# A change to a kernel

A Trainium2 kernel in raw Bass. Each change is traced through the code before it is run; then its result is given, and at the end why.

## The inputs

From the reference program:

~~~python
D_MODEL = 1024
BATCH = 1
SEQ = 256
DEPTH = 2
CHUNK = 128
N_SGU_GROUPS = 8
SGU_WIDTH = D_MODEL
SGU_GROUP = SGU_WIDTH // N_SGU_GROUPS
DIFF_HEAD_DIM = 64
N_DIFF_HEADS = D_MODEL // (2 * DIFF_HEAD_DIM)
DIFF_QK_WIDTH = N_DIFF_HEADS * 2 * DIFF_HEAD_DIM
DIFF_V_WIDTH = N_DIFF_HEADS * 2 * DIFF_HEAD_DIM
Q_BLOCK = 128
ROPE_THETA = 10000.0
N_BRANCH = 2
IN_WIDTH = 2 * SGU_WIDTH + 2 * DIFF_QK_WIDTH + DIFF_V_WIDTH + N_BRANCH * D_MODEL
SPLITS = [SGU_WIDTH, 2 * SGU_WIDTH, 2 * SGU_WIDTH + DIFF_QK_WIDTH,
          2 * SGU_WIDTH + 2 * DIFF_QK_WIDTH,
          2 * SGU_WIDTH + 2 * DIFF_QK_WIDTH + DIFF_V_WIDTH]
D_FF = 2816
ALPHA = (2.0 * DEPTH) ** 0.25
BETA = (8.0 * DEPTH) ** -0.25
LN_EPS = 1e-5
CHUNK_2 = 64
HEAD_DIM = 64
NORM_EPS = 1e-6
D_RWKV = D_MODEL // 2
N_RWKV_HEADS = D_RWKV // HEAD_DIM
D_CONV = D_MODEL // 2
CONV_WIDTH = 31
LORA_DECAY = 64
LORA_ICLR = 64
LORA_GATE = 128
GN_EPS = 1e-5 * HEAD_DIM
CONV_LN_EPS = 1e-5
N_C_LAYERS = DEPTH // 2
def setup_inputs(seed=0):
    out = dict(first_inputs(seed))
    for name, value in second_inputs(seed + 1).items():
        if name != "x":
            out[name + "_2"] = value
    return out
def setup_inputs(seed=0):
    import zlib
    import numpy as np
    out = dict(_drawn_inputs(seed))
    spreads = {}
    factors = {'gate_b': 8.0,
     'sgu_ln_g': 8.0,
     'sgu_ln_b': 8.0,
     'sgu_b': 8.0,
     'diff_ln_g': 8.0,
     'a_lnx_g_2': 4.812,
     'a_lnx_b_2': 3.525,
     'b_ln_g_2': 3.396,
     'b_ln_b_2': 3.613,
     'c_q_norm_g_2': 7.673,
     'c_k_norm_g_2': 8.0}
    for name, (base, spread) in spreads.items():
        noise = np.random.default_rng([zlib.crc32(name.encode()), seed]).standard_normal(out[name].shape)
        drawn = base * np.exp(spread * noise) if base else spread * noise
        out[name] = __import__('jax').numpy.asarray(drawn.astype(out[name].dtype))
    for name, factor in factors.items():
        out[name] = (out[name] * factor).astype(out[name].dtype)
    return out
~~~

## The kernel

This version passes the check below. Parts that the changes do not touch are left out, as marked.

~~~python
import math
from contextlib import ExitStack, contextmanager
import numpy as np
import concourse.bass as bass
import concourse.mybir as mybir
P = 128
T = 256
TB = T // P
D = 1024
KT = D // P
FF = 2816
STEP = 256
# ... lines 13 to 22 left out
HD = 64
# ... lines 24 to 30 left out
CONV = 31
# ... lines 32 to 41 left out
    def so_far(self, name):
        v = self.seen.get(name, 0)
        for i, per_pass in self.loops:
            if per_pass.get(name, 0):
                v = i * per_pass[name] + v
        return v
    def count(self, name, k=1):
        self.seen[name] = self.seen.get(name, 0) + k
    def next(self, name, k=1):
        self.count(name, k)
        return self.so_far(name)
# ... lines 53 to 57 left out
        before = dict(self.seen)
# ... lines 59 to 80 left out
def program(nc, a, out):
# ... lines 82 to 91 left out
    arena = sb("arena", [P, 15360])
# ... lines 93 to 111 left out
    scale = mhalf[:, P:P + 1]
# ... lines 113 to 118 left out
    def part(at, *shape):
        n = int(np.prod(shape))
        assert at + n <= 15360
        v = arena[:, at:at + n]
        if len(shape) == 2:
            return v.rearrange("p (a b) -> p a b", a=shape[0])
        if len(shape) == 3:
            return v.rearrange("p (a b c) -> p a b c", a=shape[0], b=shape[1])
        if len(shape) == 4:
            return v.rearrange("p (a b c d) -> p a b c d", a=shape[0], b=shape[1], c=shape[2])
        return v
# ... lines 130 to 139 left out
    v_t = part(2048, TB, D)
    uv = part(0, 2, TB, D)
    qkT = part(4096, 2, DHEADS, T)
    val = part(8192, TB, D)
    sgu_gb = part(10240, 2, D)
    sgu_w = part(12288, GROUPS, P)
    sgu_wT = part(13312, GROUPS, P)
    rope1 = hid[:, :, :].rearrange("p b n -> p (b n)")
    rope2 = sil[:, :, :].rearrange("p b n -> p (b n)")
    qh, kh = ([t[:, w, :] for t in (hid, sil)] for w in range(2))
    score_banks = ((4, 5), (1, 3))
    gate = (v_t, part(10240, TB, D))
    e_t = part(12288, 2, 384)
    a_t = part(13056, 384)
    aT = part(13440, 3, P)
    att = part(13824, 64)
    o_sq = part(14000, TB, P)
    oss = part(13888, 16)
    orstd = part(13904, 16)
    sgu_bT = part(14336, GROUPS)
    cs = part(14344, 2, TB, HD)
    tri = part(14600, P)
    lam_t = part(14728, 4, HD)
    lam_c = part(14984, 4)
    laminit = part(14988, DEPTH, 2)
    dgain = part(14992, P)
    negm_f, identb_f = part(15120, P), part(15248, 64)
    negm_wide, identb = negm_f.bitcast(bf16), identb_f.bitcast(bf16)
    negm = negm_wide[:, P:T]
    names = []
    def new(*ns):
        names.extend(ns)
    new("held", "const_ld", "half", "pre_var", "pre_rstd")
    for s in range(SLOTS):
        new(f"ld{s}", f"hi{s}", f"lo{s}", f"used{s}")
    new("up", "pb", "h_silu", "h_ready", "ht_tr", "ht_hi", "ht_ready")
    new("tr", "xt_hi", "xt_ready", "x_ready", "gen0", "gen1")
    new("var", "rstd", "gains_ld", "dve", "act", "pool")
    new("sgu_ld", "v_ready", "sgw_tr", "sgw_ready", "sgu_mm", "ha_ready")
    new("rope", "rope_tr", "qk_ready")
    new("s_ready0", "s_ready1", "smax", "e_ready", "a_ready", "a_tr", "aT_ready", "o_ready", "o_out")
    new("o_sq", "hb_ready", "gate_on", "m_ready", "lam_e", "lam_s", "qh_ready", "out_st")
    new("sq", "x_new", "done", "head_var", "head_rstd", "c_ld", "sel_ready", "fsq", "fabs", "fln", "cumT_ready", "eT1_tr", "eT1_ready")
    new("mu_ld", "ab_ld", "late_ld", "q_ready", "prev0_ld", "prev1_ld", "lmix", "lora_ready", "lora_tr", "loraT_ready", "ups_mm", "za_ready")
    new("sag_ready", "g_ready", "cum_mm", "exp_ready", "tot_mm", "tot_ready", "kk_ready", "kk_sq", "k_new", "ab_ready", "rk_ready")
# ... lines 185 to 191 stand in the diff
        return bass.AP(tensor=ap.tensor, offset=ap.offset, ap=[[0, P], [1, n]])
    kq, kp = part(0, TB, RW), part(1024, TB, RW)
    k_new = part(2048, TB, RW)
    mu_lora, mu_k = part(3072, LORA), part(3328, RW)
    g_t = part(3072, TB, RW)
    kk = part(4096, TB, RW)
    sig = part(5120, TB, RW)
    beta = part(6144, TB, RW)
    conv_o = part(7168, 4, T)
    rho = part(8192, TB, RW)
    kappa = part(9216, TB, RW)
    alpha = part(10240, TB, RW)
    convw_rows = part(10240, RW)
    r_t = part(11264, TB, RW)
    glu = part(11264, TB, RW)
    rv_t = part(12288, TB, RW)
    cgate = part(12288, TB, RW)
    iclr_base, mu_r = part(13312, RW), part(13824, RW)
    decay_base = part(14336, RW)
    convw = part(14848, 4, 32)
    conv_b = part(14336, RW)
# ... lines 213 to 218 stand in the diff
    y_sq = part(9216, TB, RW)
    yflat = y[:, :, :].rearrange("p b n -> p (b n)")
    def two(t):
        return t.rearrange("p (b n) -> p b n", b=TB)
    lora_q, lora_p, lora_m = (two(yflat[:, j * 512:(j + 1) * 512]) for j in range(3))
    loraT = yflat[:, 1536:2048].rearrange("p (w t) -> p w t", w=2)
    gluT = yflat[:, 0:4 * (CONV - 1 + T)].rearrange("p (c t) -> p c t", c=4)
    conv_g = yflat[:, 1152:1152 + RW]
    lora_up = hid[:, :, :].rearrange("p b n -> p (b n)")
    gate_up = sil[:, :, :].rearrange("p b n -> p (b n)")
    lnx_g, lnx_b = lora_up, gate_up
    k_k, k_a = (nc.alloc_sbuf_tensor_at(f"row{j}", [P, RW], f32, offset=hT_at + 4 * RW * j)[:, :] for j in range(2))
    mu_v, r_k = k_k, k_a
    gflat = gains[:, :, :].rearrange("p a n -> p (a n)")
    pair_t, pair_m = gflat[:, 0:P], gflat[:, P:2 * P]
    merge_m = [pair_m] + [gflat[:, (2 + m) * P:(3 + m) * P] for m in range(6)]
    gram_m = gflat[:, 8 * P:10 * P].rearrange("p (w t) -> p w t", w=2)
    cum_in, cum_ex = gflat[:, 10 * P:11 * P], gflat[:, 11 * P:12 * P]
    tot_m = gflat[:, 12 * P:12 * P + 2]
    h_sum, h_rstd, bonus = (gflat[:, 1544 + 16 * j:1560 + 16 * j] for j in range(3))
    tot_s = gflat[:, 1592:1596]
    state = yflat[:, 0:4 * P].rearrange("p (q n) -> p q n", q=4)
    N_t, D_t, DT_t, Z_t = ([wf[s][:, g * HALF:(g + 1) * HALF].rearrange("p (a t) -> p a t", a=4) for g in range(4)]
                           for s in range(4))
    rows_T = [nc.alloc_sbuf_tensor_at(f"rows_T{b}", [P, 4, 4, P], f32, offset=xT_at + 4 * KT * T * b) for b in range(TB)]
    ROW_A, ROW_R, ROW_B, ROW_K = range(4)
    gram_bank = (1, 3, 0, 2)
    def heads(t):
        return t.rearrange("p (h n) -> p h n", n=HD)
    def per_head(t):
        return t.rearrange("p (h a) -> p h a", a=1).broadcast_to([P, RH, HD])
    def both(t):
        return t.rearrange("p (a n) -> p a n", a=1).broadcast_to([P, TB, t.shape[1]])
    def four(t):
        return t.rearrange("p (a n) -> p a n", a=1).broadcast_to([P, 4, P])
    fqkT = part(0, 2, 8, T)
    fval = part(4096, TB, D)
    fgate = part(6144, TB, D)
    fsq_k = [fgate[:, b, HALF:D] for b in range(TB)]
    sel = part(12288, FOX, P)
    fe_t = part(12288, 2, 384)
    feT = part(13056, 2, 3, P)
    fatt = [part(13824 + 16 * q, 16) for q in range(2)]
    cumh, cuml = hTh[0][0:FOX, 0, :], hTl[0][0:FOX, 0, :]
    fbias = part(14368, 1)[0:FOX, :]
# ... lines 264 to 272 left out
    def _(sp):
# ... lines 274 to 360 left out
    def _(pool):
# ... lines 362 to 427 left out
        pool.memset(kp[0:1, 0, :], 0.0).then_inc(SEM["pool"], 1)
        pool.dma_start(k_k, bcast_row(a["a_k_k_2"], RW)).then_inc(SEM["mu_ld"], 16)
        for dst, src in ((lora_up[0:64, :], a["a_decay_up_2"][0]),
                         (lora_up[64:128, :], a["a_iclr_up_2"][0])):
            pool.dma_start(dst, src).then_inc(SEM["ab_ld"], 16)
        pool.wait_ge(SEM["pool"], c.next("pool"))
        def shift(dst, src, got):
            pool.wait_ge(SEM["q_ready"], c.next("q_ready"))
            pool.dma_start(dst[1:P, :, :], src[0:P - 1, :, :]).then_inc(SEM[got], 16)
            pool.dma_start(dst[0:1, 1, :], src[P - 1:P, 0, :]).then_inc(SEM[got], 16)
        shift(lora_p, lora_q, "prev0_ld")
        for dst, src in ((gate_up, a["a_gate_up_2"][0]), (k_a, bcast_row(a["a_k_a_2"], RW)),
                         (iclr_base, bcast_row(a["a_iclr_base_2"], RW))):
            pool.dma_start(dst, src).then_inc(SEM["ab_ld"], 16)
        shift(kp, kq, "prev1_ld")
        for dst, src in ((convw_rows[0:31, :], a["b_conv_w_2"][0]), (convw_rows[31:32, :], a["b_conv_b_2"]),
                         (mu_r, bcast_row(mu[0:1, 0:RW], RW))):
            pool.dma_start(dst, src).then_inc(SEM["ab_ld"], 16)
        pool.wait_ge(SEM["kk_ready"], c.next("kk_ready"))
        pool.dma_start(mu_v, bcast_row(mu[0:1, 2 * RW:3 * RW], RW)).then_inc(SEM["late_ld"], 16)
        power(h_rstd, h_sum, 16, "head_var", "head_rstd")
        pool.wait_ge(SEM["k_new"], c.next("k_new"))
        pool.wait_ge(SEM["g_ready"], c.next("g_ready", TB))
        for dst, src in ((r_k, bcast_row(a["a_r_k_2"].rearrange("o h n -> o (h n)"), RW)),
                         (conv_g, bcast_row(a["b_ln_g_2"], RW)), (conv_b, bcast_row(a["b_ln_b_2"], RW)),
                         (lnx_g, bcast_row(a["a_lnx_g_2"], RW)), (lnx_b, bcast_row(a["a_lnx_b_2"], RW))):
            pool.dma_start(dst, src).then_inc(SEM["late_ld"], 16)
        shift(kp, kq, "prev0_ld")
        shift(kp, kq, "prev1_ld")
        def product(dst, s0, s1, op=ALU.mult):
            pool.tensor_tensor(dst, s0, s1, op).then_inc(SEM["made"], 1)
            pool.wait_ge(SEM["made"], c.next("made"))
        pool.wait_ge(SEM["ab_ld"], c.next("ab_ld", 16 * 9))
        for g in range(4):
            pool.wait_ge(SEM["gram_ready"], c.next("gram_ready"))
            pool.tensor_tensor(N_t[g], N_t[g], four(ident[:, :]), ALU.add).then_inc(SEM["n_ready"], 1)
            pool.wait_ge(SEM["n_ready"], c.next("n_ready"))
            pool.tensor_tensor(DT_t[g], N_t[g], four(pair_t), ALU.mult).then_inc(SEM["dt_ready"], 1)
        pool.wait_ge(SEM["late_ld"], c.next("late_ld", 16 * 6))
        pool.wait_ge(SEM["rk_ready"], c.next("rk_ready"))
        product(r_t, r_t, k_new)
        pool.tensor_tensor(r_t, r_t, both(r_k), ALU.mult).then_inc(SEM["rk_made"], 1)
        pool.wait_ge(SEM["bonus_done"], c.next("bonus_done"))
        for b in range(TB):
            product(heads(r_t[:, b, :]), heads(rv_t[:, b, :]), per_head(bonus[:, 8 * b:8 * b + 8]))
# ... lines 473 to 478 stand in the diff
            power(h_rstd[:, 8 * b:8 * b + 8], h_sum[:, 8 * b:8 * b + 8], 8, "head_var", "head_rstd")
        pool.wait_ge(SEM["ya_ready"], c.next("ya_ready", TB))
        two_norms(0, 3, 0, 4)
        two_norms(0, 5, 1, 0)
        loads = [(fbias, a["c_forget_bias_2"].rearrange("o d -> d o")), (ones_c, a["c_ones"][0:FOX, 0:1])]
        for w, n in enumerate(("c_q_norm_g_2", "c_k_norm_g_2")):
            for m in range(2):
                loads.append((qk_gain[m * HD:(m + 1) * HD, w:w + 1], a[n].rearrange("o d -> d o")))
        for dst, src in loads:
            pool.dma_start(dst, src).then_inc(SEM["c_ld"], 16)
        two_norms(1, 1, 1, 2)
        def head_norms():
            for b in range(TB):
                power(frs[:, b, :], fss[:, b, :], 8, "head_var", "head_rstd")
        pool.wait_ge(SEM["used5"], c.next("used5", 3))
        pool.dma_start(sel[0:FOX, :, :], a["c_sel"]).then_inc(SEM["c_ld"], 16)
        head_norms()
        head_norms()
        pool.wait_ge(SEM["c_ld"], c.next("c_ld", 16 * 7))
        copy(selr, sel[0:FOX, :, :]).then_inc(SEM["sel_ready"], 1)
        head_norms()
        head_norms()
        two_norms(1, 3, 1, 4)
        gains_load(g2[1, 5:6, :], g2[1, 5:6, :])
        for b in range(TB):
            norm(b)
    @block.scalar
    def _(act):
        c = Counts(act, SEM["held"])
        def prep(s, dmas=1):
            act.wait_ge(SEM[f"ld{s}"], c.next(f"ld{s}", 16 * dmas))
            act.wait_ge(SEM[f"used{s}"], c.so_far(f"used{s}"))
            c.count(f"used{s}")
            act.activation(wh[s], wf[s], ACT.Copy).then_inc(SEM[f"hi{s}"], 1)
        def take_x(b, banks=(6, 7)):
            for r in range(2):
                act.wait_ge(SEM["tr"], c.next("tr"))
                act.activation(xTh[:, 4 * r:4 * r + 4, b * P:(b + 1) * P],
                               bank[banks[r]][:, :].rearrange("p (k t) -> p k t", k=4), ACT.Copy).then_inc(SEM["xt_hi"], 1)
        def silu(b, bk):
            act.activation(sil[:, b, :], bank[bk][:, 0:STEP], ACT.Silu).then_inc(SEM["h_silu"], 1)
        def first_up(b, bk):
            act.wait_ge(SEM["up"], c.next("up"))
            silu(b, bk)
        def take_hidden(b, i):
            act.wait_ge(SEM["ht_tr"], c.next("ht_tr"))
            act.activation(hTh[i][:, :, b * P:(b + 1) * P],
                           bank[6][:, :].rearrange("p (k t) -> p k t", k=2)[:, :, b * P:(b + 1) * P], ACT.Copy)\
# ... lines 527 to 539 left out
        def ffn(before, after):
# ... lines 541 to 561 left out
            with c.loop(STEPS - 3, "act ffn"):
# ... lines 563 to 568 left out
                act.activation(hTh[0][:, :, :], bank[6][:, :].rearrange("p (k t) -> p k t", k=2), ACT.Copy)\
# ... lines 570 to 626 left out
        for l in range(DEPTH):
# ... lines 628 to 640 left out
            def take_panel(n):
                for b in range(TB):
                    act.wait_ge(SEM["rope_tr"], c.next("rope_tr"))
                    act.activation(qkT[:, n // 2, 4 * (n % 2):4 * (n % 2) + 4, b * P:(b + 1) * P],
                                   bank[6 + b][:, :].rearrange("p (h t) -> p h t", h=4), ACT.Copy,
                                   scale=HD ** -0.5 if n < 2 else 1.0).then_inc(SEM["qk_ready"], 1)
# ... lines 647 to 651 left out
            evac(3, 1, lambda b, t: act.activation(val[:, b, 0:HALF], t, ACT.Copy))
            take_panel(3)
            preps(1)
            evac(1, 0, lambda b, t: act.activation(val[:, b, HALF:D], t, ACT.Copy))
# ... lines 656 to 664 left out
            def take_turned():
                act.wait_ge(SEM["a_tr"], c.next("a_tr"))
                act.activation(aT, bank[6][:, 0:384].rearrange("p (k t) -> p k t", k=3), ACT.Copy).then_inc(SEM["aT_ready"], 1)
            def take_output(h):
# ... lines 669 to 674 left out
                act.activation(y[:, :, h * P:(h + 1) * P], bank[7][:, 0:T].rearrange("p (b e) -> p b e", b=TB), ACT.Copy)\
# ... lines 676 to 713 left out
        for b in range(TB):
            ins = act.activation(glu[:, b, 0:256], bank[2 * b + 1][:, 256:512], ACT.Copy)
# ... lines 716 to 725 left out
        act.activation(loraT, bank[4][:, :].rearrange("p (w t) -> p w t", w=2), ACT.Copy).then_inc(SEM["loraT_ready"], 1)
        act.wait_ge(SEM["used3"], c.so_far("used3"))
        for b in range(TB):
            act.activation(glu[:, b, 256:512], bank[2 * b + 1][:, 0:256], ACT.Copy)
            ins = act.activation(cgate[:, b, 0:256], bank[2 * b + 1][:, 256:512], ACT.Sigmoid)
        ins.then_inc(SEM["gen1"], 1)
        act.wait_ge(SEM["cw_tr"], c.next("cw_tr"))
        act.activation(convw, bank[5][:, 0:P].rearrange("p (c j) -> p c j", c=4), ACT.Copy).then_inc(SEM["cw_ready"], 1)
        prep(2)
        def lora_out(b):
            for t in (sig, beta):
                act.wait_ge(SEM["za_ready"], c.next("za_ready"))
                act.activation(t[:, b, :], t[:, b, :], ACT.Sigmoid).then_inc(SEM["sag_ready"], 1)
            act.wait_ge(SEM["ups_mm"], c.next("ups_mm", 3))
            act.activation(g_t[:, b, :], bank[4][:, :], ACT.Copy).then_inc(SEM["g_ready"], 1)
        lora_out(0)
        act.wait_ge(SEM["used0"], c.so_far("used0"))
        for b in range(TB):
            ins = act.activation(cgate[:, b, 256:512], bank[2 * b][:, 0:256], ACT.Sigmoid)
        ins.then_inc(SEM["gen0"], 1)
        lora_out(1)
        prep(3)
        for b in range(TB):
            act.wait_ge(SEM["cum_mm"], c.next("cum_mm"))
            act.activation(rho[:, b, :], bank[6 + b][:, :], ACT.Exp, scale=DECAY).then_inc(SEM["exp_ready"], 1)
            act.activation(kappa[:, b, :], bank[6 + b][:, :], ACT.Exp, scale=-DECAY).then_inc(SEM["exp_ready"], 1)
        for b in range(TB):
            act.wait_ge(SEM["cum_mm"], c.next("cum_mm"))
            act.activation(alpha[:, b, :], bank[4 + b][:, :], ACT.Exp, scale=DECAY).then_inc(SEM["exp_ready"], 1)
        prep(0)
        prep(1)
        for b in range(TB):
            act.wait_ge(SEM["glu_tr"], c.next("glu_tr"))
            act.activation(gluT[:, :, CONV - 1 + b * P:CONV - 1 + (b + 1) * P],
                           bank[6 + b][:, :].rearrange("p (c t) -> p c t", c=4), ACT.Copy).then_inc(SEM["gluT_ready"], 1)
        act.wait_ge(SEM["tot_mm"], c.next("tot_mm"))
        act.activation(tot_s, bank[4][:, 0:4], ACT.Exp, scale=DECAY).then_inc(SEM["tot_ready"], 1)
        prep(2)
        prep(3)
        def take_rows(g, w):
            act.wait_ge(SEM["rows_tr"], c.next("rows_tr"))
            q = 2 * (g % 2)
            act.activation(rows_T[g // 2][:, q:q + 2, w:4:2, :],
                           bank[4 + g][:, :].rearrange("p (q w t) -> p q w t", q=2, w=2), ACT.Copy).then_inc(SEM["rows_ready"], 1)
        def copied(dst, g, at, got, to):
            act.wait_ge(SEM[got], c.next(got))
            act.activation(dst[g], bank[at + g % 2][:, :].rearrange("p (a t) -> p a t", a=4), ACT.Copy).then_inc(SEM[to], 1)
        def taken(dst, b, bk, got, to):
            act.wait_ge(SEM[got], c.next(got))
            act.activation(dst[:, b, :], bank[bk][:, :], ACT.Copy).then_inc(SEM[to], 1)
        for g in range(4):
            take_rows(g, ROW_A)
# ... lines 778 to 788 stand in the diff
        taken(u_s, 1, 3, "u_mm", "u_ready")
        def silu_conv(b):
            act.wait_ge(SEM["conv_n"], c.next("conv_n"))
            act.activation(y_conv[:, b, :], y_conv[:, b, :], ACT.Silu).then_inc(SEM["yb_ready"], 1)
        def y_squares(b):
            act.wait_ge(SEM["yc_ready"], c.next("yc_ready"))
            act.activation(y_sq[:, b, :], y_rwkv[:, b, :], ACT.Square).then_inc(SEM["yc_sq"], 1)
        y_squares(0)
        for b in range(TB):
            silu_conv(b)
        y_squares(1)
        c.count("gen1", 3)
        c.count("gen0", 3)
        for b in range(TB):
            take_x(b)
        prep(4, 2)
        prep(5, 2)
        out_of_mixer(RMS)
        ffn(RMS, (2, RMS))
        ffn(RMS, (1, RMS))
        into_mixer(RMS)
        def norm_in(s, at, half, squares=fsq):
            act.wait_ge(SEM[f"used{s}"], c.so_far(f"used{s}"))
            for b in range(TB):
                ins = act.activation(y[:, b, half * HALF:(half + 1) * HALF], bank[2 * b + at][:, :], ACT.Copy)
            ins.then_inc(SEM[f"gen{at}"], 1)
            act.wait_ge(SEM[f"gen{at}"], c.next(f"gen{at}"))
            for b in range(TB):
                act.activation(squares[b], y[:, b, half * HALF:(half + 1) * HALF], ACT.Square).then_inc(SEM["fsq"], 1)
        def take_heads(w, half, banks=(6, 7)):
            for b in range(TB):
                act.wait_ge(SEM["rope_tr"], c.next("rope_tr"))
                act.activation(fqkT[:, w, 4 * half:4 * half + 4, b * P:(b + 1) * P],
                               bank[banks[b]][:, :].rearrange("p (h t) -> p h t", h=4), ACT.Copy, scale=qk_gain[:, w:w + 1])\
                   .then_inc(SEM["qk_ready"], 1)
        def half_x(b, r, bk):
            act.wait_ge(SEM["tr"], c.next("tr"))
            act.activation(xTh[:, 4 * r:4 * r + 4, b * P:(b + 1) * P], bank[bk][:, :].rearrange("p (k t) -> p k t", k=4), ACT.Copy)\
               .then_inc(SEM["xt_hi"], 1)
        def gates(s, half):
            act.wait_ge(SEM[f"used{s}"], c.so_far(f"used{s}"))
            for b in range(TB):
                ins = act.activation(fgate[:, b, half * HALF:(half + 1) * HALF], bank[2 * b][:, :], ACT.Sigmoid)
            ins.then_inc(SEM["gen0"], 1)
            c.count("gen0")
        def exps(h):
# ... lines 835 to 840 left out
        def take_turned():
            act.wait_ge(SEM["a_tr"], c.next("a_tr"))
            act.activation(feT[:, 0, :, :], bank[6][:, 0:384].rearrange("p (k t) -> p k t", k=3), ACT.Copy)\
# ... lines 844 to 848 left out
        act.activation(wh[4][:, 0:KT * FOX], wf[4][:, 0:KT * FOX], ACT.Copy).then_inc(SEM["hi4"], 1)
# ... lines 850 to 853 left out
        act.activation(fabs, fabs, ACT.Exp, scale=-1.0).then_inc(SEM["act"], 1)
# ... lines 855 to 857 left out
        evac(3, 0, lambda b, t: act.activation(fval[:, b, 0:HALF], t, ACT.Copy))
# ... lines 859 to 876 left out
        evac(1, 0, lambda b, t: act.activation(fval[:, b, HALF:D], t, ACT.Copy))
# ... lines 878 to 903 left out
    def _(dve):
# ... lines 905 to 935 left out
        def moments(src, b):
# ... lines 937 to 941 left out
            dve.tensor_scalar(ve[:, b:b + 1], mv[:, b, 1:2], LN_EPS, None, ALU.add).then_inc(SEM["var"], 1)
        def normalise(dst, src, gb, b, to):
            settle(dve.scalar_tensor_tensor(src[:, b, :], src[:, b, :], mv[:, b, 0:1], gb[:, 0, :], ALU.subtract, ALU.mult))
            dve.wait_ge(SEM["rstd"], c.next("rstd"))
            dve.scalar_tensor_tensor(dst[:, b, :], src[:, b, :], rstd[:, b:b + 1], gb[:, 1, :], ALU.mult, ALU.add)\
# ... lines 947 to 950 left out
        def pre_var(b):
            dve.wait_ge(SEM["sq"], c.next("sq"))
            dve.tensor_scalar(ve[:, b:b + 1], ssq[:, 2 * b:2 * b + 1], 1.0 / D, RMS_EPS, ALU.mult, ALU.add)\
# ... lines 954 to 958 left out
        class LayerNorm:
            def __init__(self, then_rms=False):
                self.then_rms, self.last, self.to_rms = then_rms, False, then_rms
            def variance(self, b):
                summed(b)
                for h in range(2):
                    at = slice(h * HALF, (h + 1) * HALF)
                    ins = dve.scalar_tensor_tensor(y[:, b, at], x[:, b, at], ALPHA, bank[2 * b + h][:, :], ALU.mult, ALU.add)
# ... lines 967 to 977 left out
        class RmsNorm:
            def __init__(self, factor, last=False):
                self.factor, self.last, self.to_rms = factor, last, not last
            def variance(self, b):
# ... lines 982 to 984 left out
                settle(dve.tensor_tensor(ssq[:, 2 * b:2 * b + 1], ssq[:, 2 * b:2 * b + 1], ssq[:, 2 * b + 1:2 * b + 2], ALU.add))
                dve.tensor_scalar(ve[:, b:b + 1], ssq[:, 2 * b:2 * b + 1], 1.0 / (D * self.factor ** 2),
                                  RMS_EPS / self.factor ** 2, ALU.mult, ALU.add).then_inc(SEM["var"], 1)
            def scaled(self, b):
# ... lines 989 to 995 left out
                dve.tensor_tensor(x[:, b, :], x[:, b, :], y[:, b, :], ALU.add).then_inc(SEM["done" if self.last else "x_new"], 1)
# ... lines 997 to 1073 left out
        for l in range(DEPTH):
# ... lines 1075 to 1093 left out
            dve.tensor_reduce(lam_c[:, 0:2], lam4[:, :, 0, :], X, ALU.add).then_inc(SEM["lam_s"], 1)
            for n in range(4):
                p, at = n % 2, 1 - n % 2
                dve.wait_ge(SEM[f"used{2 * at + 1}"], c.so_far(f"used{2 * at + 1}"))
                for b in range(TB):
# ... lines 1099 to 1112 left out
                    dve.tensor_tensor(y[:, b, p * HALF:(p + 1) * HALF], rope1, rope2, ALU.add).then_inc(SEM["rope"], 1)
# ... lines 1114 to 1123 left out
            def spatial(b):
                dve.wait_ge(SEM["sgu_mm"], c.next("sgu_mm"))
                for g in range(GROUPS):
                    at = slice(g * P, (g + 1) * P)
                    ins = dve.scalar_tensor_tensor(u_t[:, b, at], bank[4 + 2 * b + g // 4][:, (g % 4) * P:(g % 4 + 1) * P],
                                                   sgu_bT[:, g:g + 1], u_t[:, b, at], ALU.add, ALU.mult)
# ... lines 1130 to 1143 left out
            def combine():
# ... lines 1145 to 1151 left out
                dve.scalar_tensor_tensor(a_t[:, 0:P], e_t[:, 0, 0:P], att[:, 8:9], e_t[:, 1, 0:P], ALU.mult, ALU.add)
                dve.scalar_tensor_tensor(a_t[:, P:P + T], e_t[:, 0, P:P + T], att[:, 10:11], e_t[:, 1, P:P + T],
                                         ALU.mult, ALU.add).then_inc(SEM["a_ready"], 1)
            def gate_panel(n, s):
                dve.wait_ge(SEM[f"used{s}"], c.so_far(f"used{s}"))
                p = n % 2
                for b in range(TB):
                    ins = dve.tensor_tensor(gate[n // 2][:, b, p * HALF:(p + 1) * HALF], bank[2 * b][:, :],
                                            gains[:, n // 2, p * HALF:(p + 1) * HALF], ALU.add)
# ... lines 1161 to 1176 left out
            dve.tensor_scalar(oss, oss, 1.0 / P, LN_EPS, ALU.mult, ALU.add).then_inc(SEM["head_var"], 1)
# ... lines 1178 to 1199 left out
            def mixed(b):
                dve.tensor_tensor(gate[0][:, b, :], gate[0][:, b, :], gate[1][:, b, :], ALU.add).then_inc(SEM["m_ready"], 1)
# ... lines 1202 to 1232 left out
        for b in range(TB):
            ins = dve.tensor_tensor(lora_q[:, b, :], bank[2 * b + 1][:, 0:LORA], mu_lora, ALU.mult)
        ins.then_inc(SEM["q_ready"], 1)
        dve.wait_ge(SEM["q_ready"], c.next("q_ready"))
        for b in range(TB):
            ins = dve.tensor_tensor(lora_m[:, b, :], bank[2 * b + 1][:, 0:LORA], lora_q[:, b, :], ALU.subtract)
        ins.then_inc(SEM["gen1"], 1)
        def unmixed(dst, mu, at, s):
            dve.wait_ge(SEM[f"used{s}"], c.so_far(f"used{s}"))
            for b in range(TB):
                ins = dve.tensor_tensor(kq[:, b, :], bank[2 * b + at][:, :], mu, ALU.mult)
            ins.then_inc(SEM["q_ready"], 1)
            dve.wait_ge(SEM["q_ready"], c.next("q_ready"))
            for b in range(TB):
                ins = dve.tensor_tensor(dst[:, b, :], bank[2 * b + at][:, :], kq[:, b, :], ALU.subtract)
            ins.then_inc(SEM[f"gen{at}"], 1)
            dve.wait_ge(SEM[f"gen{at}"], c.so_far(f"gen{at}"))
        def mixed_in(dst, src, got):
            dve.wait_ge(SEM[got], c.next(got, 32))
            return dve.tensor_tensor(dst, dst, src, ALU.add)
        c.count("gen0")
        unmixed(k_new, mu_k, 0, 1)
        low(0)
        mixed_in(lora_m, lora_p, "prev0_ld").then_inc(SEM["lmix"], 1)
        low(1)
        settle(mixed_in(k_new, kp, "prev1_ld"))
        dve.wait_ge(SEM["mu_ld"], c.next("mu_ld", 16))
        dve.tensor_tensor(kk, k_new, both(k_k), ALU.mult).then_inc(SEM["kk_ready"], 1)
        dve.wait_ge(SEM["kk_ready"], c.next("kk_ready"))
        dve.wait_ge(SEM["kk_sq"], c.next("kk_sq", TB))
        settle(dve.tensor_reduce(h_sum, kq.rearrange("p b (h n) -> p (b h) n", n=HD), X, ALU.add))
        dve.tensor_scalar(h_sum, h_sum, 1e-24, None, ALU.max).then_inc(SEM["head_var"], 1)
        low(2)
        def lora_in(b):
            dve.wait_ge(SEM["ups_mm"], c.next("ups_mm", 2))
            c.count("ups_mm")
            dve.tensor_tensor(sig[:, b, :], bank[6][:, :], decay_base, ALU.add).then_inc(SEM["za_ready"], 1)
            dve.tensor_tensor(beta[:, b, :], bank[7][:, :], iclr_base, ALU.add).then_inc(SEM["za_ready"], 1)
        dve.wait_ge(SEM["ab_ld"], c.next("ab_ld", 16 * 9))
        lora_in(0)
        dve.wait_ge(SEM["head_rstd"], c.next("head_rstd"))
        kk_h = kk.rearrange("p b (h n) -> p (b h) n", n=HD)
        settle(dve.tensor_tensor(kk_h, kk_h, h_rstd.rearrange("p (h a) -> p h a", a=1).broadcast_to([P, 16, HD]), ALU.mult))
        lora_in(1)
        c.count("gen1", 3)
# ... lines 1278 to 1287 stand in the diff
        dve.scalar_tensor_tensor(k_new, kq, 1.0, k_new, ALU.add, ALU.mult).then_inc(SEM["k_new"], 1)
        dve.tensor_tensor(beta, kk, beta, ALU.mult).then_inc(SEM["dve"], 1)
        dve.wait_ge(SEM["dve"], c.next("dve"))
        dve.wait_ge(SEM["exp_ready"], c.next("exp_ready", 6))
        dve.scalar_tensor_tensor(alpha, kk, small_scale, alpha, ALU.mult, ALU.mult)
        settle(dve.scalar_tensor_tensor(beta, beta, -1.0, kappa, ALU.mult, ALU.mult))
        dve.tensor_tensor(kappa, k_new, kappa, ALU.mult).then_inc(SEM["ab_ready"], 1)
        low(0)
        dve.wait_ge(SEM["gluT_ready"], c.next("gluT_ready", TB))
        c.count("gen1")
        unmixed(r_t, mu_r, 1, 2)
        low(1)
        settle(mixed_in(r_t, kp, "prev0_ld"))
        dve.scalar_tensor_tensor(rho, r_t, small_scale, rho, ALU.mult, ALU.mult).then_inc(SEM["rk_ready"], 1)
        low(2)
        low(3)
        dve.wait_ge(SEM["late_ld"], c.next("late_ld", 16 * 6))
        c.count("gen0")
        unmixed(rv_t, mu_v, 0, 1)
        def masked(dst, bk, mask, got, to):
            dve.wait_ge(SEM[got], c.next(got))
            dve.tensor_tensor(dst, bank[bk][:, :].rearrange("p (a t) -> p a t", a=4), four(mask), ALU.mult).then_inc(SEM[to], 1)
        def key_grams(u):
            dve.wait_ge(SEM["gram_mm"], c.next("gram_mm"))
            dve.tensor_tensor(k_grams[u // 2][:, 2 * (u % 2):2 * (u % 2) + 2, :, :],
                              bank[4 + u % 4][:, :].rearrange("p (a w t) -> p a w t", a=2, w=2),
# ... lines 1314 to 1321 stand in the diff
                else:
                    ins = dve.scalar_tensor_tensor(conv_o[:, ct, :], gluT[:, ct, j:j + T], convw[:, ct, j:j + 1],
                                                   conv_o[:, ct, :], ALU.mult, ALU.add)
                ins.then_inc(SEM["dve"], 1)
                c.count("dve")
        for g in range(2):
            masked(N_t[g], gram_bank[g], gram_m[:, 0, :], "gram_mm", "gram_ready")
        mixed_in(rv_t, kp, "prev1_ld").then_inc(SEM["v_in"], 1)
        for g in range(2, 4):
            masked(N_t[g], gram_bank[g], gram_m[:, 0, :], "gram_mm", "gram_ready")
        low(1)
        dve.wait_ge(SEM["v_in"], c.next("v_in"))
        dve.wait_ge(SEM["cw_ready"], c.next("cw_ready"))
        for u in range(4):
            key_grams(u)
        dve.wait_ge(SEM["lo1"], c.so_far("lo1"))
        for g in range(4):
            masked(D_t[g], gram_bank[g], pair_m, "turned", "d_ready")
        for u in range(4, 8):
            key_grams(u)
        tap(0)
        for g in range(4):
            masked(b_grams[g], 4 + g, gram_m[:, 1, :], "gram_mm", "gram_ready")
        dve.wait_ge(SEM["rk_made"], c.next("rk_made"))
        dve.tensor_reduce(bonus, r_t.rearrange("p b (h n) -> p (b h) n", n=HD), X, ALU.add).then_inc(SEM["bonus_done"], 1)
        j = 1
        for m in range(1, 7):
            for g in range(4):
                masked(Z_t[g], gram_bank[g], merge_m[m], "z_mm", "zp_ready")
                for _ in range(2 if g % 2 and m < 5 else 1):
                    if j < CONV:
                        tap(j)
                        j += 1
        while j < CONV:
            tap(j)
            j += 1
        dve.wait_ge(SEM["dve"], c.so_far("dve"))
        dve.sem_inc(SEM["conv_done"], 1)
        for o in range(2):
            dve.memset(state[o * HD:(o + 1) * HD, :, (1 - o) * HD:(2 - o) * HD], 0.0)
        dve.wait_ge(SEM["s_mm"], c.next("s_mm"))
        dve.wait_ge(SEM["tot_ready"], c.next("tot_ready"))
        for o in range(2):
            f = slice(o * HD, (o + 1) * HD)
            ins = dve.scalar_tensor_tensor(state[f, :, f], bank[4][f, 0:256].rearrange("p (q n) -> p q n", q=4), 1.0 / small_scale,
                                           tot_s[f, :].rearrange("p (q a) -> p q a", a=1).broadcast_to([HD, 4, HD]), ALU.mult, ALU.mult)
        ins.then_inc(SEM["state_in"], 1)
        def centred(b):
            dve.wait_ge(SEM["y_mm"], c.next("y_mm"))
            s = h_sum[:, 8 * b:8 * b + 8]
            settle(dve.tensor_reduce(s, heads(bank[2 * b][:, :]), X, ALU.add))
            settle(dve.tensor_scalar(s, s, -1.0 / HD, None, ALU.mult))
            dve.tensor_tensor(heads(y_rwkv[:, b, :]), heads(bank[2 * b][:, :]), per_head(s), ALU.add).then_inc(SEM["yc_ready"], 1)
        def spread(b):
            dve.wait_ge(SEM["yc_sq"], c.next("yc_sq"))
            s = h_sum[:, 8 * b:8 * b + 8]
            settle(dve.tensor_reduce(s, heads(y_sq[:, b, :]), X, ALU.add))
            dve.tensor_scalar(s, s, 1.0 / HD, GN_EPS, ALU.mult, ALU.add).then_inc(SEM["head_var"], 1)
        def gated_y(b):
# ... lines 1381 to 1384 left out
            dve.tensor_tensor(t, t, r_t[:, b, :], ALU.add).then_inc(SEM["ya_ready"], 1)
        def conv_stats(b):
# ... lines 1387 to 1389 left out
            dve.tensor_scalar(ve[:, b:b + 1], mv[:, b, 1:2], LN_EPS, None, ALU.add).then_inc(SEM["var"], 1)
            settle(dve.scalar_tensor_tensor(y_conv[:, b, :], bank[6 + b][:, :], mv[:, b, 0:1], conv_g, ALU.subtract, ALU.mult))
        dve.wait_ge(SEM["post_made"], c.next("post_made"))
# ... lines 1393 to 1396 left out
        for b in range(TB):
            dve.wait_ge(SEM["rstd"], c.next("rstd"))
            dve.scalar_tensor_tensor(y_conv[:, b, :], y_conv[:, b, :], rstd[:, b:b + 1], conv_b, ALU.mult, ALU.add)\
# ... lines 1400 to 1414 left out
        def head_squares(squares=fsq):
            for b in range(TB):
                dve.wait_ge(SEM["fsq"], c.next("fsq"))
                settle(dve.tensor_reduce(fss[:, b, :], squares[b].rearrange("p (h d) -> p h d", d=HD), X, ALU.add))
                dve.tensor_scalar(fss[:, b, :], fss[:, b, :], 1.0 / HD, RMS_EPS, ALU.mult, ALU.add).then_inc(SEM["head_var"], 1)
# ... lines 1420 to 1473 left out
        dve.tensor_scalar(flog, bank[1][0:FOX, 0:T], fbias, None, ALU.add).then_inc(SEM["gen1"], 1)
# ... lines 1475 to 1478 left out
        settle(dve.tensor_tensor_scan(fabs, ones_c.broadcast_to([FOX, T]), flog, 0.0, ALU.mult, ALU.add))
# ... lines 1480 to 1545 left out
    def _(pe):
# ... lines 1547 to 1691 left out
        for l in range(DEPTH):
# ... lines 1693 to 1766 left out
            for _ in range(2):
# ... lines 1768 to 1775 left out
            for _ in range(2):
# ... lines 1777 to 1784 left out
            for _ in range(2):
# ... lines 1786 to 1792 left out
            for _ in range(2):
# ... lines 1794 to 1797 left out
            for _ in range(2):
# ... lines 1799 to 1807 left out
            for _ in range(2):
# ... lines 1809 to 1824 left out
        for ct in range(4):
            ins = pe.transpose(bank[5][:, ct * 32:(ct + 1) * 32], convw_rows[0:32, ct * P:(ct + 1) * P], ident[0:32, 0:32])
# ... lines 1827 to 1856 left out
        for b in range(TB):
            for ct in range(4):
                ins = pe.transpose(bank[6 + b][:, ct * P:(ct + 1) * P], glu[:, b, ct * P:(ct + 1) * P], ident[:, :])
# ... lines 1860 to 1929 left out
                pe.wait_ge(SEM["d_ready"], c.next("d_ready"))
                four_products(gram_bank[g], N_t[g], D_t[g], "z_mm")
            if m == 1:
                pe.wait_ge(SEM["gram_ready"], c.next("gram_ready", 4))
            for g in range(4):
                pe.wait_ge(SEM["zp_ready"], c.next("zp_ready"))
                pe.wait_ge(SEM["dt_ready"], c.so_far("dt_ready") + max(0, g - 1))
                if m < 6:
                    pe.wait_ge(SEM["d_ready"], c.so_far("d_ready") + max(0, g - 1))
                    four_products(4 + g % 2, DT_t[g], Z_t[g], "d_mm")
                four_products(6 + g % 2, Z_t[g], DT_t[g], "dt_mm")
            c.count("dt_ready", 4)
        def state_in(b, bk, q, w):
            pe.matmul(bank[bk][:, q * P:(q + 1) * P], rows_T[b][:, q, w, :], state[:, q, :], start=True, stop=False)
        def first_w(b, bk):
            for h in range(RH):
                if b and h % 2 == 0:
                    state_in(b, bk, h // 2, ROW_A)
                ins = pe.matmul(bank[bk][:, h * HD:(h + 1) * HD], k_grams[2 * b + h % 2][:, h // 2, 0, :], tokens(rv_t, b, h),
                                start=not b, stop=not b or h % 2 == 1)
            ins.then_inc(SEM["w_mm"], 1)
        def solved(b, bk):
            pe.wait_ge(SEM["w_ready"], c.next("w_ready"))
            for h in range(RH):
                ins = pe.matmul(bank[bk][:, h * HD:(h + 1) * HD], DT_t[2 * b + h % 2][:, h // 2, :], tokens(w_s, b, h),
                                start=True, stop=True)
            ins.then_inc(SEM["u_mm"], 1)
        def outputs_of(b, bk):
            for h in range(RH):
                o = bank[bk][:, h * HD:(h + 1) * HD]
                if b and h % 2 == 0:
                    state_in(b, bk, h // 2, ROW_R)
                pe.matmul(o, k_grams[2 * b + h % 2][:, h // 2, 1, :], tokens(rv_t, b, h), start=not b, stop=False)
                ins = pe.matmul(o, b_grams[2 * b + h % 2][:, h // 2, :], tokens(u_s, b, h), start=False,
                                stop=not b or h % 2 == 1)
            ins.then_inc(SEM["y_mm"], 1)
        pe.wait_ge(SEM["v_in"], c.next("v_in"))
        first_w(0, 4)
        pe.wait_ge(SEM["dt_ready"], c.so_far("dt_ready"))
        solved(0, 5)
        pe.wait_ge(SEM["u_ready"], c.next("u_ready"))
        for h in range(RH):
            o = bank[4][(h % 2) * HD:(h % 2 + 1) * HD, (h // 2) * HD:(h // 2 + 1) * HD]
            pe.matmul(o, tokens(kappa, 0, h), tokens(rv_t, 0, h), start=True, stop=False)
            ins = pe.matmul(o, tokens(beta, 0, h), tokens(u_s, 0, h), start=False, stop=True)
# ... lines 1975 to 1980 stand in the diff
            ins.then_inc(SEM["convT"], 1)
        pe.wait_ge(SEM["state_in"], c.next("state_in"))
        first_w(1, 1)
        solved(1, 3)
        pe.wait_ge(SEM["u_ready"], c.next("u_ready"))
        outputs_of(1, 2)
        pe.wait_ge(SEM["yb_ready"], c.next("yb_ready", TB))
        def second_exit(src, ready):
            turn(0, src, ready)
            for _ in range(2):
                x_in()
            free(0, False)
            for h in range(2):
                unit(h, h, 0, bank[0][:, :])
            turn(1, src, ready)
            free(1, False)
            for h in range(2):
                ins = unit(2 + h, h, 0, bank[1][:, :])
            ins.then_inc(SEM["half"], 1)
            for _ in range(2):
                x_in()
            last_blocks(y)
        second_exit(lambda b, k: (y_rwkv if k < 4 else y_conv)[:, b, (k % 4) * P:(k % 4 + 1) * P], "ya_ready")
        ffn(y, "x_ready", y)
        ffn(y, "x_ready", y)
        into_mixer(y)
        def turn_heads(half, banks=(6, 7)):
            for b in range(TB):
                pe.wait_ge(SEM["rope"], c.next("rope"))
                for q in range(4):
                    ins = pe.transpose(bank[banks[b]][:, q * P:(q + 1) * P],
                                       y[:, b, half * HALF + q * P:half * HALF + (q + 1) * P], ident[:, :])
                ins.then_inc(SEM["rope_tr"], 1)
        def heads_in():
            pe.wait_ge(SEM["qk_ready"], c.next("qk_ready", 2))
        def scores(h):
            q = h % 2
            for at, t, n in ((0, slice(0, P), P), (P, slice(P, T), T)):
                o = [bank[score_banks[q][m]][:, at:at + n] for m in range(2)]
                for m in range(2):
                    pair = selr[:, 2 * h + m, :]
                    pe.matmul(o[m], identb, negm_wide[:, T - n:T], start=True, stop=False)
                    pe.matmul(o[m], pair, cumh[:, 0:n], start=False, stop=False)
                    pe.matmul(o[m], pair, cuml[:, 0:n], start=False, stop=False)
                for m in range(2):
# ... lines 2026 to 2119 left out
        for _ in range(2):
# ... lines 2121 to 2142 left out
    before, up_to = r[:, None] < r[None, :], r[:, None] <= r[None, :]
# ... lines 2144 to 2175 left out
~~~

## The check

Each version is built for the chip and then run in the instruction-level simulator with its race detector on. The run must end, and the outputs must be finite and agree with the reference within bounds. A version can fail by a data race, a semaphore race, a deadlock, NaN or inf, wrong values, a read of memory that it has not written, or a refusal by the build. The simulator fills memory that was never written with NaN and refuses most reads of bytes that still belong to an earlier tile.

## Change 1, to the kernel above

~~~diff
--- before.py
+++ after.py
@@ -185,7 +185,7 @@
     new("cw_tr", "cw_ready", "glu_ready", "glu_tr", "gluT_ready", "conv_done", "convT", "conv_n", "yb_ready", "v_in")
     new("rows_tr", "rows_ready", "gram_mm", "gram_ready", "n_ready", "turned", "z_mm", "zp_ready", "d_mm", "d_ready", "dt_mm", "dt_ready")
     new("w_mm", "w_ready", "u_mm", "u_ready", "s_mm", "state_in", "y_mm", "yc_ready", "yc_sq", "ya_ready")
-    new("made", "rk_made", "bonus_done", "post_made")
+    new("made", "tap", "tap0", "tap_in", "rk_made", "bonus_done", "post_made")
     SEM = {n: ctx.enter_context(nc.semaphore(n)) for n in names}
     block = ctx.enter_context(nc.Block())
     def bcast_row(ap, n):
@@ -213,6 +213,7 @@
     k_grams = [part(at, 4, 2, P) for at in (0, 1024, 4096, 5120)]
     b_grams = [part(at, 4, P) for at in (10240, 10752, 8192, 8704)]
     w_s = part(13312, TB, RW)
+    tap_s = part(13312, 4, T)
     u_s = part(2048, TB, RW)
     y_rwkv = part(6144, TB, RW)
     y_conv = part(7168, TB, RW)
@@ -473,6 +474,13 @@
         product(r_t, r_t, both(lnx_b), ALU.add)
         product(r_t, r_t, g_t)
         pool.tensor_tensor(g_t, g_t, both(lnx_g), ALU.mult).then_inc(SEM["post_made"], 1)
+        pool.wait_ge(SEM["tap0"], c.next("tap0"))
+        for n in range(CONV - 1):
+            pool.wait_ge(SEM["tap_in"], c.next("tap_in"))
+            if n:
+                pool.wait_ge(SEM["tap"], c.next("tap"))
+            pool.tensor_tensor(conv_o[:, 3, :], conv_o[:, 3, :], tap_s[:, n % 4, :], ALU.add).then_inc(SEM["tap"], 1)
+        c.count("tap")
         for b in range(TB):
             norm(b)
         for b in range(TB):
@@ -778,11 +786,21 @@
         prep(1)
         for g in range(4):
             take_rows(g, ROW_R)
+        def tap(n):
+            if n >= 4:
+                act.wait_ge(SEM["tap"], c.so_far("tap") + n - 3)
+            act.activation(tap_s[:, n % 4, :], gluT[:, 3, n + 1:n + 1 + T], ACT.Copy, scale=convw[:, 3, n + 1:n + 2])\
+               .then_inc(SEM["tap_in"], 1)
+        n = 0
         for m in range(1, 7):
             for g in range(4):
                 if m < 6:
                     copied(D_t, g, 4, "d_mm", "d_ready")
                 copied(DT_t, g, 6, "dt_mm", "dt_ready")
+                for _ in range(2 if g == 3 else 1):
+                    tap(n)
+                    n += 1
+        act.wait_ge(SEM["tap"], c.next("tap", CONV - 1))
         taken(w_s, 0, 4, "w_mm", "w_ready")
         taken(u_s, 0, 5, "u_mm", "u_ready")
         taken(w_s, 1, 1, "w_mm", "w_ready")
@@ -1278,10 +1296,10 @@
         dve.wait_ge(SEM["gen1"], c.so_far("gen1"))
         c.count("gen0")
         dve.wait_ge(SEM["gen0"], c.so_far("gen0"))
+        dve.memset(gluT[:, :, 0:CONV - 1], 0.0).then_inc(SEM["dve"], 1)
+        c.count("dve")
         dve.tensor_tensor(glu, glu, cgate, ALU.mult).then_inc(SEM["glu_ready"], 1)
         c.count("glu_ready")
-        dve.memset(gluT[:, :, 0:CONV - 1], 0.0).then_inc(SEM["dve"], 1)
-        c.count("dve")
         low(3)
         dve.wait_ge(SEM["sag_ready"], c.next("sag_ready", 4))
         settle(dve.scalar_tensor_tensor(kq, beta, -1.0, both(k_a), ALU.add, ALU.mult))
@@ -1314,8 +1332,11 @@
                               gram_m.rearrange("p (a w) t -> p a w t", a=1).broadcast_to([P, 2, 2, P]), ALU.mult)\
                .then_inc(SEM["gram_ready"], 1)
         def tap(j):
-            for ct in range(4):
-                dve.wait_ge(SEM["dve"], c.so_far("dve") - 3)
+            if j == 0:
+                dve.tensor_scalar(conv_o[:, 3, :], gluT[:, 3, 0:T], convw[:, 3, 0:1], convw[:, 3, CONV:CONV + 1], ALU.mult, ALU.add)\
+                   .then_inc(SEM["tap0"], 1)
+            for ct in range(3):
+                dve.wait_ge(SEM["dve"], c.so_far("dve") - 2)
                 if j == 0:
                     ins = dve.tensor_scalar(conv_o[:, ct, :], gluT[:, ct, 0:T], convw[:, ct, 0:1], convw[:, ct, CONV:CONV + 1],
                                             ALU.mult, ALU.add)
@@ -1975,6 +1996,7 @@
         ins.then_inc(SEM["s_mm"], 1)
         outputs_of(0, 0)
         pe.wait_ge(SEM["conv_done"], c.next("conv_done"))
+        pe.wait_ge(SEM["tap"], c.next("tap", CONV - 1))
         for b in range(TB):
             for ct in range(4):
                 ins = pe.transpose(bank[6 + b][:, ct * P:(ct + 1) * P], conv_o[:, ct, b * P:(b + 1) * P], ident[:, :])
~~~

### Trace

1. The hunks, in the diff's order.
- Names: adds semaphores `tap`, `tap0`, `tap_in`.
- Layout: adds `tap_s = part(13312, 4, T)`, arena columns 13312..14335, the same columns as `w_s`.
- Pool: after `post_made`, one wait on `tap0`, then 30 adds into `conv_o[:, 3, :]`.
- ACT: 30 scaled copies of `gluT[:, 3, ...]` into `tap_s`, spread over the merge loop, then a wait for `tap` before `taken(w_s, 0, ...)`.
- DVE: the `gluT` pad memset moves above the `glu` product.
- DVE `tap(j)`: channel tile 3 gets only its j = 0 form; the loop covers tiles 0..2 and waits for `so_far - 2`.
- PE: waits for `tap` before transposing `conv_o`.

2. Trip counts. ACT runs m = 1..6, with g = 0, 1, 2 giving one tap each and g = 3 giving two: 5 per m, 30 in all, n = 0..29. Pool runs `range(CONV - 1)`, 30 trips. ACT tap n uses weight n+1 and window `n+1 : n+1+T`. For n = 0 that is weight 1 and columns 1..256. For n = 29 it is weight 30 and columns 30..285, and a `gluT` row is 30+256 = 286 wide. `tap0` uses weight 0 and bias column 31. All 31 taps of tile 3 are covered once.

3. The ring of four. Could ACT overwrite a slot that Pool has not read? For n = 4, ACT waits `tap` >= 0+4-3 = 1, and Pool's first increment comes from the add that read slot 0. For n = 17 it waits 14, the add of n = 13, same slot 1. For n = 29 it waits 26, the add of n = 25, same slot 1. ACT's `so_far("tap")` is 0 until the later `next("tap", 30)`, so the values hold.

4. Pool's chain. At n = 0 it waits `tap0` >= 1 and `tap_in` >= 1. At n = 1 it waits `tap_in` >= 2 and `tap` >= 1, so the previous in-place add has landed. At n = 29 it waits `tap_in` >= 30 and `tap` >= 29. `c.count("tap")` brings the counter to 30. Each semaphore has one incrementing engine: `tap` Pool, `tap_in` ACT, `tap0` DVE. ScalarE is a strict FIFO in the Trainium skill's PSUM page, and every `tap_in` increment sits on the producing instruction. The Pool adds are separated by completion waits, which also answers the GPSIMD page's warning about consecutive Pool instructions. No wait has two possible incrementers.

5. DVE's `dve` arithmetic. Let S increments have been issued before an instruction of tap j. With three tiles per tap, the last write of the same tile is increment S-2 (the last three are S-2, S-1, S). The wait is `so_far - 2`, exactly that one. `tap0` raises its own semaphore and leaves `dve` alone. The final `dve.wait_ge(SEM["dve"], c.so_far("dve"))` before `conv_done` covers tiles 0..2; tile 3 is covered by `tap`.

6. Who used columns 13312..14335 before ACT writes them? `iclr_base` (13312..13823) is read by `lora_in`, `mu_r` (13824..14335) by `unmixed(r_t, mu_r, 1, 2)`. Both loads belong to the nine `ab_ld` transfers that DVE waits for. `unmixed` waits on `q_ready` after the read of `mu`. ACT's first tap follows its wait on `d_mm`, and PE produces that after `zp_ready`, which DVE raises much later than `unmixed`. `rv_t` ends at 13312; `conv_b` starts at 14336; `k_grams` and `b_grams` lie elsewhere. The overlap with the old contents closes.

7. `w_s` over `tap_s`. `taken(w_s, 0, ...)` stands behind `act.wait_ge(SEM["tap"], c.next("tap", CONV - 1))`, value 30, so all Pool reads have ended.

8. What ACT reads. Is the pad of `gluT[:, 3]` visible to ACT? DVE's memset raises `dve`; DVE later executes `dve.wait_ge(SEM["dve"], c.next("dve"))` after the `beta` product, which covers it. DVE's subsequent `zp_ready` carries this through PE's `d_mm` to ACT. The interior was written by ACT itself under `gluT_ready`, which DVE waits for (`TB`), and the same route returns it. `convw` was written by ACT under `cw_ready`; DVE waits for it before `key_grams`, again ahead of `zp_ready`. These indirect waits also guard the same-engine read-after-write on ACT, the scale operand included.

9. The moved memset. It writes `yflat` columns 0..29, 286..315, 572..601 and 858..887, aliases of `lora_q` (0..511) and `lora_p` (512..1023). The DMA that read `lora_q` and wrote `lora_p` is finished once `mixed_in(lora_m, lora_p, "prev0_ld")` has waited for 32. That add is followed by settled DVE work before the memset. PE transposes `lora_m`, columns 1024 up, which the memset leaves alone. The `glu` product touches 11264..13311 only. The count of `dve` comes directly after the memset, and the next use is later, so values are unchanged.

10. Lifetime of `gluT[:, 3]`, `yflat` columns 858..1143, now read by ACT late. DVE's `state` memset may run while ACT still reads; `state` is 0..511, tiles 0 and 1 only, whose readers are DVE's own taps finished under `dve`. `conv_g` begins at 1152. Later writers of `y` come behind the second exit, which is behind PE's `tap` wait. It closes.

11. `conv_o[:, 3, :]` is columns 7936..8191, shared with `y_conv`. PE waits `conv_done` and `tap` >= 30 before transposing, and `conv_stats` writes `y_conv` from banks 6 and 7 after those transposes. `beta` and `y_rwkv` stop at 7168; `rho` and its successor `b_grams` start at 8192. No overlap.

12. Can the engines block each other? ACT first needs Pool at n = 4, the end of m = 1. Pool reaches n = 0 after `bonus_done`, the products and `tap0`. DVE runs `tap(0)`, the `b_grams` masks, then `rk_made` and `bonus_done`, all before its first `masked(Z_t...)`. So ACT's `d_mm` for m = 1 already implies `bonus_done`. Pool's products need only their own `made`. DVE does not wait for Pool inside the merge loop, and `post_made` precedes Pool's tap loop. PE's new wait depends on ACT and Pool, and ACT's taps end before ACT asks for `w_mm`. Pool's `norm` now comes after the taps, and DVE needs its results only after `convT`. No cycle appears.

13. Legality. `ACT.Copy` with a `[P, 1]` scale already appears as `scale=qk_gain[:, w:w + 1]`. Pool touches only SBUF. Semaphores total roughly 150, against the 256 on the core, of which some are reserved. `tap_s` ends at 14336, inside 15360. At most fp32 rounding could change.

14. Weighing. No fault was met. The riskiest new access is ACT's write of `tap_s` slots over `mu_r` and beneath Pool's reads; it is closed by `act.wait_ge(SEM["tap"], c.so_far("tap") + n - 3)` and by the `zp_ready` to `d_mm` route. The next riskiest is ACT's read of the `gluT` pad, closed by DVE's `dve` wait before `exp_ready`. The forecast is a pass, with some doubt left for the omitted PE lines.

Verdict before the run: it passes the check (chance of passing: 87 in 100).

### Result

The version passed the check. It also gave the right result on a Trainium2 chip.

## Why change 1 passed

A near version failed with a data race:

~~~text
RaceCondition: Single-core race (core 0)
WRITE(arena) without proper synchronization with prior op READ(arena) which is Pool instruction #134, but this WRITE is only synchronized with Pool instructions through #131.
Prior Instruction I-1031 :  PL TensorTensor wait:S[tap]>=28 out=[dt.float32@arena_set+7936:[[15360, 128], [1, 256]]] in=[dt.float32@arena_set+7936:[[15360, 128], [1, 256]], dt.float32@arena_set+13312:[[15360, 128], [1, 256]]] op=AluOpType.add  update:S[tap]++1
[cut]
~~~

From that version to this one:

~~~diff
--- before.py
+++ after.py
@@ -801,5 +801,5 @@
                     tap(n)
                     n += 1
-        c.count("tap", CONV - 1)
+        act.wait_ge(SEM["tap"], c.next("tap", CONV - 1))
         taken(w_s, 0, 4, "w_mm", "w_ready")
         taken(u_s, 0, 5, "u_mm", "u_ready")
~~~

The place that the near version broke is the reuse of arena columns 13312..14335. `tap_s` and `w_s` are both `part(13312, ...)`. ACT writes both, while Pool reads `tap_s`.

ACT's last tap, n = 29, waits for `tap` >= 29 - 3 = 26, so it knows only that the add of n = 25 has ended. `taken(w_s, 0, 4, "w_mm", "w_ready")` then writes 13312..13823, which are slots 0 and 1. The adds of n = 28 (slot 0) and n = 29 (slot 1) may still be reading them. The line that closes this is `act.wait_ge(SEM["tap"], c.next("tap", CONV - 1))`, value 30, reached only after all 30 adds.

The near version had `c.count("tap", CONV - 1)` there, which moves Python's counter and emits no wait. Its message fits. The prior Pool read has `wait:S[tap]>=28` and input `arena_set+13312`, so it is n = 28, slot 0. It is #134, so "only synchronized with Pool instructions through #131" is n = 25, exactly what the last ring wait gives. The message does not name the writer; likely it is `taken(w_s, 0, ...)`.

The rule, from the message and the code: a rewrite of shared columns that another engine reads needs a wait that covers the last reader, and a count is not a wait.

The chip result comes from its own run.

The trace in hindsight. The forecast was right. Step 7 decided it: it names the `w_s` over `tap_s` reuse and the wait of value 30. Step 3 supplies the other half, "For n = 29 it waits 26, the add of n = 25", which the near message confirms as #131 against #134. The last step ranks the ring slots and the `gluT` pad as riskiest, while the near run shows the hand-over to `w_s` as a place that does break. Step 12 on `norm` and `convT`, and step 10 on later writers of `y`, rest partly on left-out lines. Step 13's "roughly 150" recounts to 149 only if `SLOTS`, which is not printed, is 6. The pass settles the doubt about the omitted PE lines for this check.

To carry over. When a staging ring shares its columns with a later buffer, check that the later buffer's first write waits for the ring's last reader: the ring's own reuse wait stops a few trips short (here at 26 of 30), and a counter update such as `c.count` emits no wait.
